# A change to a kernel

A Trainium2 kernel in Tile. Each change is traced through the code before it is run; then its result is given, and at the end why.

## The reference

~~~python
import numpy as np
def setup_inputs():
    batch, m, k, n = 16, 512, 512, 512
    return {
        "a": np.random.randn(batch, k, m).astype(np.float32),
        "b": np.random.randn(batch, n, k).astype(np.float32),
    }
def reference(a: np.ndarray, b: np.ndarray) -> np.ndarray:
    return np.matmul(a.transpose(0, 2, 1), b.transpose(0, 2, 1)).astype(np.float32)
import numpy as _np_drawn
_drawn = setup_inputs
def setup_inputs():
    _np_drawn.random.seed(27415084)
    return _drawn()
~~~

## The kernel

This version passes the check below.

~~~python
from contextlib import ExitStack
import concourse.bass as bass
import concourse.tile as tile
from concourse import bass_utils, mybir
from concourse.masks import make_identity
from concourse._compat import with_exitstack
@with_exitstack
def kernel_body(
    ctx: ExitStack,
    tc: tile.TileContext,
    a: bass.AP,
    b: bass.AP,
    out: bass.AP,
):
    nc = tc.nc
    P = 128
    B, K, M = a.shape
    _, N, _ = b.shape
    KO = K // P
    KJ = KO // 2
    MO = M // P
    NR = 2 * N // P
    assert B % 2 == 0 and B > 8
    f32 = mybir.dt.float32
    cdt = mybir.dt.bfloat16
    a_v = a.rearrange("b (ki ko) m -> b ki ko m", ko=KO)
    b_v = b.rearrange("(p g) (ni r) k -> p (g ni) r k", g=2, r=NR)
    out_v = out.rearrange("b (mi mo) n -> b mi mo n", mo=MO)
    LOADS = 4
    PAIRS = 3
    OUTS = 5
    LAG = 3
    TAIL = 3
    H = B // 2
    STORED = H - (H - OUTS) + 1
    stored = tc.alloc_semaphore("stored")
    all_stored = nc.sync.alloc_register("all_stored")
    with tc.tile_critical():
        sb = lambda name, shape, dt: ctx.enter_context(nc.sbuf_tensor(name, shape, dt))
        ps = lambda name, shape, dt: ctx.enter_context(nc.psum_tensor(name, shape, dt))
        sem = tc.alloc_semaphore
        a_sb = [sb(f"a_sb{s}", [P, KO, M], f32) for s in range(LOADS)]
        b_sb = [sb(f"b_sb{s}", [P, NR, K], f32) for s in range(PAIRS)]
        o_sb = [sb(f"o_sb{s}", [P, 2, MO, N], f32) for s in range(OUTS)]
        a_bf = [sb(f"a_bf{s}", [P, KO, M], cdt) for s in range(2)]
        b_bf = sb("b_bf", [P, NR, K], cdt)
        bt_sb = [sb(f"bt_sb{s}", [P, KJ, N], f32) for s in range(2)]
        identity = sb("identity", [P, P], f32)
        bt_ps = ps("bt_ps", [P, KJ, NR, P], f32)
        o_ps = [ps(f"o_ps{s}", [P, MO // 2, N], f32) for s in range(2)]
        a_in = [sem(f"a_in{s}") for s in range(LOADS)]
        b_in = [sem(f"b_in{s}") for s in range(PAIRS)]
        o_out = [sem(f"o_out{s}") for s in range(OUTS)]
        turned = sem("turned")
        summed = sem("summed")
        last_go = sem("last_go")
        id_go = sem("id_go")
        bc_go = sem("bc_go")
        bt_go = sem("bt_go")
        ac_go = sem("ac_go")
        od_go = sem("od_go")
        oa_go = sem("oa_go")
        def store(eng, j, part=slice(0, 2)):
            eng.dma_start(
                out_v[2 * j + part.start:2 * j + part.stop].rearrange("b p mo n -> p b mo n"),
                o_sb[j % OUTS][:, part],
            ).then_inc(o_out[j % OUTS] if j + OUTS < H else stored, 16)
        def run_sp(sp):
            for i in range(B):
                for p in ([0] if i == 0 else [(i + 1) // 2] if i % 2 and i + 1 < B else []):
                    if p >= PAIRS:
                        sp.wait_ge(turned, p - PAIRS + 1)
                    sp.dma_start(b_sb[p % PAIRS][:], b_v[p]).then_inc(b_in[p % PAIRS], 16)
                s, use = i % LOADS, i // LOADS
                if use:
                    sp.wait_ge(summed, MO * (i - LOADS) + 1)
                if i % 2 == 0 and i // 2 >= OUTS:
                    sp.wait_ge(o_out[i // 2 % OUTS], 16 * (i // 2 // OUTS))
                sp.dma_start(a_sb[s][:], a_v[i]).then_inc(a_in[s], 16)
            for j in range(H - TAIL, H - 1):
                sp.wait_ge(summed, MO * (2 * j + 2) + 3)
                store(sp, j)
            sp.wait_ge(summed, MO * (B - 1) + 3)
            store(sp, H - 1, slice(0, 1))
            sp.wait_ge(last_go, 3)
            store(sp, H - 1, slice(1, 2))
            sp.reg_mov(all_stored, 16 * STORED)
        def run_pool(pool):
            pool.sem_inc(od_go, 1)
            pool.sem_inc(oa_go, 1)
            pool.memset(identity[:], 0.0).then_inc(id_go, 1)
            pool.wait_ge(id_go, 1)
            pool.affine_select(
                out=identity[:],
                in_=identity[:],
                compare_op=mybir.AluOpType.not_equal,
                fill=1.0,
                base=0,
                pattern=[[-1, P]],
                channel_multiplier=1,
            ).then_inc(id_go, 1)
        def cast_a(act, i):
            s = i % LOADS
            act.wait_ge(a_in[s], 16 * (i // LOADS + 1))
            act.copy(a_bf[i % 2][:], a_sb[s][:]).then_inc(ac_go, 1)
        def copy_out(eng, i, rm, go):
            q = rm if isinstance(rm, int) else rm.stop - 1
            eng.wait_ge(summed, MO * i + q + 1)
            copy = eng.copy if eng is nc.scalar else eng.tensor_copy
            h = q // 2
            p = rm - 2 * h if isinstance(rm, int) else slice(None)
            copy(o_sb[i // 2 % OUTS][:, i % 2, rm, :], o_ps[h][:, p, :]).then_inc(go, 1)
        def run_dve(dve):
            def cast_b(p, h):
                n = 3 if h and p + 1 == H else 1
                r = slice(h * NR // 2, (h + 1) * NR // 2)
                dve.wait_ge(b_in[p % PAIRS], 16 * (p // PAIRS + 1))
                dve.tensor_copy(b_bf[:, r, :], b_sb[p % PAIRS][:, r, :]).then_inc(bc_go, n)
            def turn(p, g):
                if g == 0:
                    dve.wait_ge(turned, p + 1)
                dve.tensor_copy(
                    bt_sb[g][:].rearrange("p j (ni r) -> p j ni r", r=NR),
                    bt_ps[:].rearrange("p j r (g ni) -> p g j ni r", g=2)[:, g],
                ).then_inc(bt_go, 1)
            cast_b(0, 0)
            cast_b(0, 1)
            turn(0, 0)
            for p in range(H):
                if p + 1 < H:
                    cast_b(p + 1, 0)
                copy_out(dve, 2 * p, slice(0, 2), od_go)
                turn(p, 1)
                if p + 1 < H:
                    cast_b(p + 1, 1)
                    copy_out(dve, 2 * p + 1, slice(0, 2), od_go)
                    turn(p + 1, 0)
            copy_out(dve, B - 1, slice(0, 2), last_go)
        def run_act(act):
            cast_a(act, 0)
            for i in range(B - 1):
                cast_a(act, i + 1)
                copy_out(act, i, slice(2, 4), oa_go)
                j, odd = divmod(i - LAG, 2)
                if odd and 0 <= j < H - TAIL:
                    store(act, j)
            copy_out(act, B - 1, 2, last_go)
            copy_out(act, B - 1, 3, last_go)
        def run_pe(pe):
            def take(s, n=1):
                pe.wait_ge(s, n).then_inc(s, -n)
            def turn(h):
                take(bc_go)
                w = b_bf[:].bitcast(f32).rearrange("p r (pk j) -> p r j pk", j=KJ)
                for j in range(KJ):
                    for r in range(h * NR // 2, (h + 1) * NR // 2):
                        last = pe.transpose(bt_ps[:, j, r, :], w[:, r, j, :], identity[:])
                if h:
                    last.then_inc(turned, 1)
            def half(x, h):
                a_r = a_bf[x][:].rearrange("p rk (pm rm) -> p rk rm pm", rm=MO)
                bt_h = bt_sb[x][:].bitcast(cdt).rearrange("p j (n h) -> p j h n", h=2)
                if h == 0:
                    if x == 0:
                        take(bt_go)
                    take(ac_go)
                take((od_go, oa_go)[h])
                for q in range(2):
                    for rk in range(KO):
                        last = pe.matmul(
                            o_ps[h][:, q, :],
                            a_r[:, rk, 2 * h + q, :],
                            bt_h[:, rk // 2, rk % 2, :],
                            start=(rk == 0),
                            stop=(rk == KO - 1),
                        )
                    last.then_inc(summed, 1)
            pe.wait_ge(id_go, 2)
            turn(0)
            turn(1)
            with pe.Fori(0, H) as _i:
                half(0, 0)
                half(0, 1)
                take(bt_go)
                turn(0)
                half(1, 0)
                turn(1)
                half(1, 1)
        run_sp(nc.sync)
        run_pool(nc.gpsimd)
        run_dve(nc.vector)
        run_act(nc.scalar)
        run_pe(nc.tensor)
    nc.sync.wait_ge(stored, nc.sync.snap(all_stored))
_INS = ['a', 'b']
_OUTS = [((16, 512, 512), 'float32')]
def kernel(**inputs):
    import numpy as _np
    import concourse.bacc as _bacc
    import concourse.tile as _tile
    from concourse import mybir as _mybir
    from concourse.bass_utils import run_bass_kernel_spmd as _run
    nc = _bacc.Bacc("TRN2", target_bir_lowering=False, num_devices=1)
    arrays, args = {}, []
    for name in _INS:
        a = _np.ascontiguousarray(inputs[name])
        if a.dtype.kind in "iu":
            a = a.astype(_np.int64)
        arrays[f"in_{name}_dram"] = a
        args.append(nc.dram_tensor(f"in_{name}_dram", a.shape, _mybir.dt.from_np(a.dtype), kind="ExternalInput").ap())
    for i, (shape, dtype) in enumerate(_OUTS):
        dt = _mybir.dt.from_np(_np.dtype(dtype))
        args.append(nc.dram_tensor(f"out_{i}_dram", shape, dt, kind="ExternalOutput").ap())
    with _tile.TileContext(nc) as tc:
        kernel_body(tc, *args)
    r = _run(nc, [arrays], core_ids=[0])
    got = tuple(r.results[0][f"out_{i}_dram"] for i in range(len(_OUTS)))
    return got[0]
~~~

## The check

Each version is built for the chip and then run in the instruction-level simulator with its race detector on. The run must end, and the outputs must be finite and agree with the reference within bounds. A version can fail by a data race, a semaphore race, a deadlock, NaN or inf, wrong values, a read of memory that it has not written, or a refusal by the build. The simulator fills memory that was never written with NaN and refuses most reads of bytes that still belong to an earlier tile. Tile gives a tile its slot at its first write; tiles of one tag take their slots in the order in which the code first writes them, while other ready work may be reordered; a deadlock over slots is found when the kernel is built.

## Change 1, to the kernel above

~~~diff
--- before.py
+++ after.py
@@ -27,8 +27,8 @@
     b_v = b.rearrange("(p g) (ni r) k -> p (g ni) r k", g=2, r=NR)
     out_v = out.rearrange("b (mi mo) n -> b mi mo n", mo=MO)
     LOADS = 4
-    PAIRS = 3
-    OUTS = 5
+    PAIRS = 2
+    OUTS = 6
     LAG = 3
     TAIL = 3
     H = B // 2
@@ -66,23 +66,21 @@
                 o_sb[j % OUTS][:, part],
             ).then_inc(o_out[j % OUTS] if j + OUTS < H else stored, 16)
         def run_sp(sp):
-            for i in range(B):
-                for p in ([0] if i == 0 else [(i + 1) // 2] if i % 2 and i + 1 < B else []):
-                    if p >= PAIRS:
-                        sp.wait_ge(turned, p - PAIRS + 1)
-                    sp.dma_start(b_sb[p % PAIRS][:], b_v[p]).then_inc(b_in[p % PAIRS], 16)
-                s, use = i % LOADS, i // LOADS
-                if use:
-                    sp.wait_ge(summed, MO * (i - LOADS) + 1)
-                if i % 2 == 0 and i // 2 >= OUTS:
-                    sp.wait_ge(o_out[i // 2 % OUTS], 16 * (i // 2 // OUTS))
-                sp.dma_start(a_sb[s][:], a_v[i]).then_inc(a_in[s], 16)
-            for j in range(H - TAIL, H - 1):
-                sp.wait_ge(summed, MO * (2 * j + 2) + 3)
+            def load(p):
+                if p >= PAIRS:
+                    sp.wait_ge(turned, p - PAIRS + 1)
+                sp.dma_start(b_sb[p % PAIRS][:], b_v[p]).then_inc(b_in[p % PAIRS], 16)
+            ahead = PAIRS + (LAG + 3) // 2
+            for p in range(ahead):
+                load(p)
+            for j in range(H - TAIL):
+                sp.wait_ge(summed, MO * (2 * j + 1 + LAG) + 3)
                 store(sp, j)
+                if j + ahead < H:
+                    load(j + ahead)
             sp.wait_ge(summed, MO * (B - 1) + 3)
             store(sp, H - 1, slice(0, 1))
-            sp.wait_ge(last_go, 3)
+            sp.wait_ge(last_go, 2)
             store(sp, H - 1, slice(1, 2))
             sp.reg_mov(all_stored, 16 * STORED)
         def run_pool(pool):
@@ -137,15 +135,22 @@
                     turn(p + 1, 0)
             copy_out(dve, B - 1, slice(0, 2), last_go)
         def run_act(act):
+            def load(i):
+                if i % 2 == 0 and i // 2 >= OUTS:
+                    act.wait_ge(o_out[i // 2 % OUTS], 16 * (i // 2 // OUTS))
+                act.dma_start(a_sb[i % LOADS][:], a_v[i]).then_inc(a_in[i % LOADS], 16)
+            for i in range(LOADS):
+                load(i)
             cast_a(act, 0)
             for i in range(B - 1):
                 cast_a(act, i + 1)
                 copy_out(act, i, slice(2, 4), oa_go)
-                j, odd = divmod(i - LAG, 2)
-                if odd and 0 <= j < H - TAIL:
+                if i + LOADS < B:
+                    load(i + LOADS)
+                j, odd = divmod(i - 1, 2)
+                if odd and H - TAIL <= j < H - 1:
                     store(act, j)
-            copy_out(act, B - 1, 2, last_go)
-            copy_out(act, B - 1, 3, last_go)
+            copy_out(act, B - 1, slice(2, 4), last_go)
         def run_pe(pe):
             def take(s, n=1):
                 pe.wait_ge(s, n).then_inc(s, -n)
~~~

### Trace

1. Hunks in order.
- Constants: `PAIRS = 2`, `OUTS = 6`. Touches b_sb, b_in, o_sb, o_out and the routing of stores to `stored`.
- `run_sp`: SP no longer loads `a`. It loads `b` five pairs ahead, then runs stores 0..4 interleaved with the remaining `b` loads, then the two halves of store 7. The `last_go` wait goes from 3 to 2.
- `run_act`: ACT now issues the `a` loads, with the o_out waits but without the explicit `sp.wait_ge(summed, MO * (i - LOADS) + 1)`. It stores j with H-TAIL <= j < H-1, and the last copy is a single instruction.

2. Space. Per partition, b_sb takes NR*K*4 = 8*512*4 = 16 KiB per slot and o_sb takes 2*4*512*4 = 16 KiB per slot. One slot goes and one is added. The total is 32 + 32 + 96 + 8 + 8 + 8 + 0.5 = 184.5 KiB, unchanged. The semaphore count is also unchanged.

3. b_sb reuse. `ahead` = 2 + 6//2 = 5. Loads 0 and 1 are free. Load 2 waits turned>=1, load 3 turned>=2, load 4 turned>=3. Load p overwrites pair p-2. The value p-1 of `turned` is posted by the second-half transposes of pair p-2 (pair 0 in the prologue gives 1, trip i gives i+2). Those transposes follow two `take(bc_go)`, and both casts of pair p-2 completed to feed them. The DVE reads are therefore finished. b_in[0] gets 16, 32, 48, 64 for pairs 0, 2, 4, 6, and cast_b waits 16*(p//2+1). Since each load follows the finished casts of its predecessor, no two loads in flight share a b_in. The slot reuse is ordered.

4. Can SP block on its new order? H = 8.
- Store 0 waits summed >= 4*4+3 = 19 (batch 4). Load 5 then waits turned>=4 (trip 2).
- Store 1 waits 27 (batch 6, trip 3). Load 6 waits turned>=5 (trip 3).
- Store 2 waits 35 (batch 8, trip 4, before that trip's turns). Load 7 waits turned>=6 (trip 4).
- Stores 3 and 4 wait 43 and 51.

Who needs those loads? DVE asks for pair 5 at p=4 in `cast_b(p + 1, 0)`, before it copies batch 8. Store 0 and turned>=4 need only trips up to 2, so load 5 is reachable. Pair 6 is asked for at p=5. Load 6 needs turned 5, which comes from pair 4 in trip 3. Pair 7 is asked for at p=6. Load 7 needs turned 6, from pair 5 cast at p=4. Summed 35 needs batch 8's third group, which needs only copies through batch 7 and `turn(4, 0)`, all before DVE reaches p=4. No cycle closes on the b side.

5. ACT's o_out waits. Load 12 is issued at i=8 and waits o_out[0] >= 16*(6//6) = 16, from store 0. Load 14 is issued at i=10 and waits o_out[1] >= 16, from store 1. With j+6 < 8, exactly j=0,1 use o_out. At i=8 ACT has already waited summed>=36, and store 0 needed 19 behind load 4's turned>=3, so SP reaches it. At i=10 summed is 44, and store 1 needed 27 behind load 5's turned>=4. Neither depends on anything ACT issues later. ACT cannot stall here for ever.

6. a_sb reuse without the removed `summed` wait. Load i+4 is issued after `copy_out(act, i, slice(2, 4), oa_go)`, whose wait is q=3: summed >= 4i+4. Queue order on ACT alone would not show that `act.copy(a_bf...)` of batch i has completed before the DMA starts. The semaphore does: PE's `take(ac_go)` for batch i needed that cast's completion before any matmul counted in 4i+1..4i+4. For i=0, load 4 follows summed>=4; for i=11, load 15 follows summed>=48. The new path is at least as strong as the old 4i+1. a_in[0] gets 16, 32, 48, 64 for batches 0, 4, 8, 12, with one load in flight per slot.

7. a_bf and the start of ACT. Loads 0..3 go first, with no waits. cast_a(i+1) overwrites the buffer of batch i-1, and ACT has by then waited summed >= 4(i-1)+4, all of batch i-1's matmuls. This order is untouched. PE needs cast 0 then cast 1, and both precede copy_out(0), so trip 0 runs.

8. ACT's stores. `divmod(i - 1, 2)` with odd=1 gives i = 2j+2: i=12 gives j=5, i=14 gives j=6. Does store 5 see batch 11's copies finished? ACT's previous wait is summed >= 52, after batch 12. Batch 12's half 0 took an od_go and its half 1 an oa_go. Each semaphore starts with one Pool increment, so the thirteenth take needs copy 11's increment. Both engines' writes of batches 10 and 11 are complete, by semaphore rather than queue position. Store 6 follows summed>=60 in the same way and covers batches 12 and 13. j runs 0..4 on SP, 5 and 6 on ACT, 7 on SP: each pair once.

9. SP's stores. Store j waits at 4(2j+4)+3, above the 4(2j+2)+3 that proves copies of batch 2j+1, so j=0..4 read finished data. Store 7's first half waits 63, which needs batch 14's copies in both halves. The second half waits last_go>=2: one increment from DVE, one from ACT's single `copy_out(act, B - 1, slice(2, 4), last_go)`. Two increments exist in all, so the wait can be met only by both.

10. Shape of that last copy. q=3, h=1, p=slice(None): o_sb[...][:, 1, 2:4, :] and o_ps[1][:, :, :] are both [128, 2, 512] fp32, the same form as every earlier ACT copy. It waits summed>=64, so PE no longer writes those banks.

11. o_sb reuse with six slots. Batches 12 and 13 write slot 0, and 14 and 15 slot 1. DVE's copy of batch 12 waits summed>=50, which follows PE's take of cast 12, which follows a_in of load 12, issued after ACT's o_out[0] wait. Batch 14 has the same chain through o_out[1]. Batch 13 follows batch 12 on both engines. Slots 2..5 are used once.

12. Final count. STORED = 8 - 2 + 1 = 7. Stores j=2..6 give five increments of 16 and store 7 gives two: 7*16 = 112, matching the register. The wait is for the full sum, so mixing SP and ACT completions is harmless. All are full multiples, as the Trainium skill's DMA page requires for landed data.

13. Legality. DMAs from ACT and SP are both HWDGE; the loads are fp32 to fp32, so no cast arises. Every new wait is on a semaphore allocated above.

14. Weighing. The riskiest new access is the `a` load issued by ACT over a slot that ACT's own cast reads. It is closed by `eng.wait_ge(summed, MO * i + q + 1)` in copy_out together with PE's `take(ac_go)`. The store/load interleave on SP shows no cycle, and the counts for `last_go`, `stored` and o_out agree. The forecast is that the version passes.

Verdict before the run: it passes the check (chance of passing: 93 in 100).

### Result

The version passed the check. It also gave the right result on a Trainium2 chip.

## Why change 1 passed

A near version failed with a data race:

~~~text
RaceCondition: Single-core race (core 0)
WRITE(o_sb0) without proper synchronization with prior op READ(o_sb0) that updates o_out0 to 16, but this WRITE only waited on o_out0 >= 0. The prior op is SDMA packets on HWDGE queue of SP (qSPDynamicHW) engines 0,1,2,3,4,5,6,7,8,9,10,11,12,13,14,15 (#6 on engine 0).
Prior Instruction I-67 :  SP DMACopy wait:S[summed]>=19 out=[dt.float32@out_0_dram_set:[[2048, 128], [262144, 2], [1, 2048]]] in=[dt.float32@o_sb0_set:[[4096, 128], [2048, 2], [1, 2048]]] queue=qSPDynamicHW mode=Copy oob_is_err=True cce_op=AluOpType.bypass single_packet=False ant_dge_precooked=True  update:S[o_out0]+=16
[cut]
~~~

From that version to this one:

~~~diff
--- before.py
+++ after.py
@@ -28,6 +28,6 @@
     out_v = out.rearrange("b (mi mo) n -> b mi mo n", mo=MO)
     LOADS = 4
-    PAIRS = 3
-    OUTS = 5
+    PAIRS = 2
+    OUTS = 6
     LAG = 3
     TAIL = 3
@@ -137,4 +137,6 @@
         def run_act(act):
             def load(i):
+                if i % 2 == 0 and i // 2 >= OUTS:
+                    act.wait_ge(o_out[i // 2 % OUTS], 16 * (i // 2 // OUTS))
                 act.dma_start(a_sb[i % LOADS][:], a_v[i]).then_inc(a_in[i % LOADS], 16)
             for i in range(LOADS):
~~~

The change moves the `a` loads from SP to ACT. In the kernel before it, the o_out wait ahead of an `a` load was what kept output slots from being rewritten while a store still read them. The easiest break was losing that wait. Here ACT's `load` keeps `act.wait_ge(o_out[i // 2 % OUTS], 16 * (i // 2 // OUTS))`.

With `OUTS = 6`, load 12 waits o_out[0] >= 16 and load 14 waits o_out[1] >= 16. Batch 12's cast waits for that load, PE takes the cast's `ac_go`, and the DVE copy into slot 0 waits summed >= 50. ACT's own copy comes later than its wait. So both engines write after store 0 has finished reading.

The near version has five slots and no such wait. Its SP store of slot 0, issued after `S[summed]>=19`, posts o_out0 to 16, yet the later write "only waited on o_out0 >= 0". The message does not name that writer; it is likely a copy of batch 10, which reuses slot 0 there. Summed shows that matmuls ran, not that a store's DMA finished reading. The code and the message together decide this: the store's completion semaphore frees its source. With the sixth slot, pairs 6 and 7 still reuse slots 0 and 1.

The trace in hindsight. The forecast was right. Step 11 decided it: it follows load 12's o_out[0] wait through a_in, the cast and PE to the copies that rewrite slot 0, and the same for slot 1. Step 5 shows that the added waits cannot block, since stores 0 and 1 need summed 19 and 27 while ACT has already seen 36 and 44.

The recount of space (184.5 KiB), `turned`, summed, `last_go` (2) and `stored` (112) agrees with the code. None rests on left-out lines. Step 14 ranks the a_sb reload as riskiest, whereas the near version failed at o_sb, which step 11 had closed. The passing run agrees with the finding of no cycle in step 4.

To carry over. When loads move to another engine's queue, check that each wait which stood before them moves too or that a path at least as strong replaces it, above all one on a store's completion semaphore that protects a buffer the load itself never touches, and follow it to every engine that rewrites that buffer.
